# A change to a kernel

A Trainium2 kernel in raw Bass for eight cores. Each change is traced through the code before it is run; then its result is given, and at the end why.

## The inputs

From the reference program:

~~~python
D_MODEL = 1024
BATCH = 1
SEQ = 512
DEPTH = 1
N_META = 16
MLA_HEADS = 8
QK_NOPE_DIM = 128
QK_ROPE_DIM = 64
V_HEAD_DIM = 128
Q_LORA_RANK = 384
KV_LORA_RANK = 256
ROPE_THETA = 10000.0
Q_BLOCK = 128
SOFTMAX_SCALE = (QK_NOPE_DIM + QK_ROPE_DIM) ** -0.5
D_ATTN = MLA_HEADS * V_HEAD_DIM
SSM_HEADS = 16
SSM_HEAD_DIM = 64
SSM_GROUPS = 2
HEADS_PER_GROUP = SSM_HEADS // SSM_GROUPS
SSM_STATE = 128
SSM_CONV = 4
CHUNK = 128
D_SSM = SSM_HEADS * SSM_HEAD_DIM
D_XBC = D_SSM + 2 * SSM_GROUPS * SSM_STATE
D_MIX = D_ATTN + D_SSM
D_FF = 2816
FFN_CONV = 3
EPS = 1e-6
IN_SPLITS = (Q_LORA_RANK, KV_LORA_RANK, QK_ROPE_DIM, D_SSM, D_XBC, SSM_HEADS)
D_IN = sum(IN_SPLITS)
kernel_name = 'hymba_mla_ssd_convffn_layer'
_drawn_inputs = setup_inputs
def setup_inputs(seed: int = 0) -> dict:
    key = jax.random.key(seed)
    ks = jax.random.split(key, 26)
    f32 = jnp.float32
    def nrm(k, shape, scale):
        return scale * jax.random.normal(k, shape, f32)
    def gain(k, n):
        return 1.0 + 0.05 * jax.random.normal(k, (DEPTH, n), f32)
    dt0 = jnp.exp(jax.random.uniform(ks[17], (DEPTH, SSM_HEADS), f32, math.log(1e-3), math.log(1e-1)))
    return {
        'x': nrm(ks[0], (BATCH, SEQ, D_MODEL), 1.0),
        'meta_tokens': nrm(ks[1], (N_META, D_MODEL), 1.0),
        'norm_mix_pre': gain(ks[2], D_MODEL),
        'norm_mix_post': gain(ks[3], D_MODEL),
        'norm_ffn_pre': gain(ks[4], D_MODEL),
        'norm_ffn_post': gain(ks[5], D_MODEL),
        'w_in': nrm(ks[6], (DEPTH, D_MODEL, D_IN), D_MODEL ** -0.5),
        'q_a_norm': gain(ks[7], Q_LORA_RANK),
        'w_uq': nrm(ks[8], (DEPTH, Q_LORA_RANK, MLA_HEADS, QK_NOPE_DIM + QK_ROPE_DIM), Q_LORA_RANK ** -0.5),
        'kv_a_norm': gain(ks[9], KV_LORA_RANK),
        'w_ukv': nrm(ks[10], (DEPTH, KV_LORA_RANK, MLA_HEADS, QK_NOPE_DIM + V_HEAD_DIM), KV_LORA_RANK ** -0.5),
        'attn_out_norm': gain(ks[11], D_ATTN),
        'ssm_conv_w': nrm(ks[12], (DEPTH, SSM_CONV, D_XBC), SSM_CONV ** -0.5),
        'ssm_conv_b': nrm(ks[13], (DEPTH, D_XBC), 0.02),
        'ssm_dt_bias': dt0 + jnp.log(-jnp.expm1(-dt0)),
        'ssm_A_log': jnp.log(jax.random.uniform(ks[14], (DEPTH, SSM_HEADS), f32, 1.0, 16.0)),
        'ssm_D': 1.0 + 0.1 * jax.random.normal(ks[15], (DEPTH, SSM_HEADS), f32),
        'ssm_norm': gain(ks[16], D_SSM),
        'w_out': nrm(ks[18], (DEPTH, D_MIX, D_MODEL), D_MIX ** -0.5),
        'w_up': nrm(ks[19], (DEPTH, D_MODEL, 2 * D_FF), D_MODEL ** -0.5),
        'ffn_conv_w': nrm(ks[20], (DEPTH, FFN_CONV, 2 * D_FF), FFN_CONV ** -0.5),
        'ffn_conv_b': nrm(ks[21], (DEPTH, 2 * D_FF), 0.02),
        'w_down': nrm(ks[22], (DEPTH, D_FF, D_MODEL), D_FF ** -0.5),
    }
def setup_inputs(seed=0):
    import zlib
    import numpy as np
    out = dict(_drawn_inputs(seed))
    spreads = {}
    factors = {'ssm_conv_b': 3.247, 'ffn_conv_b': 3.312}
    for name, (base, spread) in spreads.items():
        noise = np.random.default_rng([zlib.crc32(name.encode()), seed]).standard_normal(out[name].shape)
        drawn = base * np.exp(spread * noise) if base else spread * noise
        out[name] = __import__('jax').numpy.asarray(drawn.astype(out[name].dtype))
    for name, factor in factors.items():
        out[name] = (out[name] * factor).astype(out[name].dtype)
    return out
~~~

## The kernel

This version passes the check below. Parts that the changes do not touch are left out, as marked.

~~~python
from contextlib import ExitStack
import concourse.bass as bass
import numpy as np
from concourse import mybir
F32 = mybir.dt.float32
F32R = mybir.dt.float32r
BF16 = mybir.dt.bfloat16
ALU = mybir.AluOpType
ACT = mybir.ActivationFunctionType
AX = mybir.AxisListType
P = 128
BANK = 512
CORES = 8
D, SEQ, META = 1024, 512, 16
TOK = META + SEQ
OWN = SEQ // CORES
HALO = 2
WIN = OWN + HALO
W0 = TOK - WIN
HALF = TOK // 2
KD = D // P
HEADS, NOPE, ROPE, DV = 8, 128, 64, 128
R_Q, R_KV = 384, 256
KQ, KKV = R_Q // P, R_KV // P
SCALE = float(NOPE + ROPE) ** -0.5
SH, SP, GROUPS, STATE, TAPS = 16, 64, 2, 128, 4
D_SSM = SH * SP
XT = D_SSM // P
HG = SH // GROUPS
GC = HG * SP
CT = XT + 2 * GROUPS
PAST = 4
KEYT = PAST + 1
D_FF, FTAPS = 2816, 3
KF = D_FF // P
CF = 2 * KF
UPC = KF // 2
ROWS = HEADS * WIN
RT = 5
RW = 106
CWIN = 70
EPS = 1e-6
NEG = -1e30
V_PRE = 0
V_QA = V_PRE + KD
V_KVA = V_QA + KQ
V_ATT = V_KVA + KKV
V_SN = V_ATT + HEADS
V_FF = V_SN + XT
V_CW = V_FF + KD
V_CB = V_CW + TAPS * CT
V_FW = V_CB + CT
V_FB = V_FW + FTAPS * CF
V_DTB = V_FB + CF
V_AL = V_DTB + 1
V_VALID = V_AL + 1
NV = V_VALID + PAST
STREAM = (
# ... lines 59 to 61 left out
    + [("B0", D, True), ("B1", D, True)]
    + [("C0", D, True), ("C1", D, True)]
    + [(f"uq{i}", min(2, 9 - 2 * i) * BANK, False) for i in range(5)]
    + [(f"uk{i}", 4 * R_KV, False) for i in range(2)]
    + [(f"z{k}", D, False) for k in range(KD)]
    + [(f"uv{i}", 4 * KKV * DV, False) for i in range(2)]
    + [(f"xs{m}", D, True) for m in range(XT)]
    + [(f"out{k}", D, False) for k in range(2 * KD)]
    + [(f"up{i}", D, False) for i in range(4 * UPC)]
    + [(f"dn{j}", D, False) for j in range(KF)]
)
AT = {name: i for i, (name, _, _) in enumerate(STREAM)}
SPLITS = [name for name, _, split in STREAM if split]
SPLIT_AT = {name: j for j, name in enumerate(SPLITS)}
SLOTS = 9
PARTS = 6
EXTRA = 14
FFN = AT["up0"]
LEAD = 4
def slot_at(i):
    if i < FFN:
        return i % SLOTS
    if i < FFN + EXTRA:
        return SLOTS + i - FFN
    turn = (i - FFN - EXTRA) % (SLOTS + EXTRA)
    return (FFN + turn) % SLOTS if turn < SLOTS else turn
def part_at(j):
    return j % PARTS
def before(place, i):
    return [b for b in range(i) if place(b) == place(i)]
def ahead(last, lead):
    last = min(last, len(SPLITS) - 1)
    return max(j for j in range(len(SPLITS)) if j <= last or AT[SPLITS[j]] <= AT[SPLITS[last]] + lead)
def layer(nc, x_t, x_win, weights, vectors, skip, gains, cos, sin, rope_win, score_mask, y_t):
    with ExitStack() as ctx:
        def sem(name):
            return ctx.enter_context(nc.semaphore(name))
        top = [(nc.sbuf_base + 63) // 64 * 64]
        def size(shape, dt):
            n = 4 if dt != BF16 else 2
            for s in shape[1:]:
                n *= s
            return n
        def fixed(name, shape, dt=F32):
            t = nc.alloc_sbuf_tensor_at(name, shape, dt, offset=top[0])
            top[0] += (size(shape, dt) + 63) // 64 * 64
            return t
        TB = 4 * TOK
# ... lines 110 to 115 left out
        after = fixed("after", [P, P])
# ... lines 117 to 154 left out
        POOL = 28
        def at(name, shape, off, dt=F32):
            assert off * TB + size(shape, dt) <= POOL * TB, name
            return nc.alloc_sbuf_tensor_at(name, shape, dt, offset=pool0 + int(off * TB))
# ... lines 159 to 193 left out
        mask32 = at("score_mask_32", [WIN, TOK], 23)
        attn_t = at("attn_t", [P, HEADS, WIN], 0)
        sq = [at(f"window_square_{i}", [P, KD, WIN], (1, 3)[i]) for i in range(2)]
        yg = at("y_gated", [P, XT, WIN], 2)
        ssm_t = at("ssm_t", [P, XT, WIN], 4)
        mix_n = at("mix_n", [P, KD, WIN], 1)
        x2g = at("x2_by_gain", [P, KD, WIN], 2)
        gain_b = at("gain_last", [P, D], 5)
        acs_mov = at("acs_moving", [WIN, SH, WIN], 0)
        dec = at("decay", [WIN, SH, WIN], 26)
        skip_d = at("skip_diagonal", [WIN, SH, WIN], 7)
        xs_tok = at("xs_tok", [WIN, D_SSM], 18)
        state = at("state", [P, D_SSM], 20)
        off = [o_x]
        def late(name, shape, dt=F32):
            t = nc.alloc_sbuf_tensor_at(name, shape, dt, offset=off[0])
            off[0] += (size(shape, dt) + 63) // 64 * 64
            assert off[0] <= o_x_end
            return t
# ... lines 213 to 232 left out
        ps = ctx.enter_context(nc.psum_tensor("ps", [P, 8, BANK], F32))
# ... lines 234 to 238 left out
        s_used = sem("block_multiplied")
# ... lines 240 to 259 left out
        s_kvhi, s_kvlo, s_kthi, s_ktlo = sem("kv_hi"), sem("kv_lo"), sem("kv_tok_hi"), sem("kv_tok_lo")
        s_plo = sem("probs_lo")
        s_S, s_max, s_exp, s_P, s_T, s_pt = (
            sem(n) for n in ("scores_ready", "max_ready", "exps_ready", "probs_ready", "probs_turned", "probs_t"))
        s_ztanh, s_zs = sem("z_tanh"), sem("z_silu")
        s_ol, s_olc = sem("o_lat_done"), sem("o_lat_copied")
        s_xg, s_gpost = sem("x_window_normed"), sem("gain_post")
        s_osq, s_ocopy, s_osum, s_oss, s_rat, s_at = (
            sem(n) for n in ("o_squared", "o_copied", "o_squares_added", "o_square_sums", "rstd_attn", "attn_t"))
        s_conv, s_tanh, s_silu = sem("conv_done"), sem("conv_tanh"), sem("silu_ready")
        s_bturn, s_btok = sem("b_turned"), sem("b_tok_ready")
        s_xturn, s_xw_tok, s_xdte, s_st = (
            sem(n) for n in ("xs_turned", "xs_tok_copied", "xs_weighted", "state_done"))
# ... lines 273 to 278 left out
        s_mixsq, s_mixss, s_ysq2, s_yb = (
            sem(n) for n in ("mix_squared", "mix_square_sums", "y_half_squared", "y_bias"))
# ... lines 281 to 285 left out
        def slot_of(name):
            return slot_at(AT[name]), len(before(slot_at, AT[name]))
        def landed(name):
            slot, n = slot_of(name)
            return s_land[slot], 16 * (n + 1)
        def used(name):
            return s_used, AT[name] + 1
        def block_of(name):
            return ring[slot_of(name)[0]][:, 0:STREAM[AT[name]][1]]
        def lower_of(name):
            return wlo[slot_of(name)[0]][:, 0:STREAM[AT[name]][1]]
        def pair(b, r=P, w=HALF):
            return ps[0:r, 2 * b:2 * b + 2, 0:w]
        def two(ap):
            return ap.rearrange("p (a b) -> p a b", a=2)
        def rows(r):
            return min(RW, ROWS - RW * r)
        def key_rows(t):
            return P if t < PAST else TOK - PAST * P
        WHOLE = ((0, HALF), (HALF, TOK))
        TILES = [("kd", 80, WHOLE), ("kv0", P, WHOLE), ("kv1", P, WHOLE), ("B0", P, WHOLE), ("B1", P, WHOLE),
                 ("C0", P, ((TOK - CWIN, TOK),)), ("C1", P, ((TOK - CWIN, TOK),))] + \
                [(f"xs{m}", P, WHOLE) for m in range(XT)]
        TILE = {name: n for n, (name, _, _) in enumerate(TILES)}
        CONVS = ["B0", "B1", "C0", "C1"] + [f"xs{m}" for m in range(XT)]
        CONV_CH = {"B0": XT, "B1": XT + 1, "C0": XT + 2, "C1": XT + 3} | {f"xs{m}": m for m in range(XT)}
        ST_SSQ, ST_RQ, ST_NM, ST_DEN, ST_RDEN, ST_LAST, ST_EPS = 0, 2, 4, 10, 16, 42, 60
        eps = stat[:, ST_EPS:ST_EPS + 1]
        def col(c, n=P):
            return stat[0:n, c:c + 1]
        block = ctx.enter_context(nc.Block())
        @block.sync
        def _(sp):
            def load(i):
                name, n, _ = STREAM[i]
                slot = slot_at(i)
                if before(slot_at, i):
                    sp.wait_ge(s_used, before(slot_at, i)[-1] + 1)
                sp.dma_start(ring[slot][:, 0:n], weights[name]).then_inc(s_land[slot], 16)
            sp.dma_start(vec[:, :], vectors).then_inc(s_vec, 16)
# ... lines 326 to 330 left out
            sp.dma_start(mask32[:, :], score_mask).then_inc(s_tab, 16)
            sp.dma_start(cos_t[:, :], cos).then_inc(s_tab, 16)
            sp.dma_start(sin_t[:, :], sin).then_inc(s_tab, 16)
            sp.dma_start(rope_q[:, :, :], rope_win).then_inc(s_tab, 16)
            sp.dma_start(skip_b[:, :], skip.broadcast_to([WIN, SH])).then_inc(s_tab, 16)
            sp.dma_start(gpost_rows[:, :], gains[0:1, :].rearrange("a (t p) -> (a t) p", p=P)).then_inc(s_tab, 16)
            for i in range(2, AT["out0"]):
                load(i)
            sp.wait_ge(*used("uv1"))
            for e in range(6):
                load(AT[f"up{e}"])
            sp.dma_start(gain_b[:, :], gains[1:2, :].broadcast_to([P, D])).then_inc(s_gain, 16)
            for i in range(AT["out0"], AT["out4"]):
                load(i)
            sp.wait_ge(s_M, 1)
            load(AT["up6"])
            for i in range(AT["out4"], AT["out8"]):
                load(i)
            sp.wait_ge(s_yps, GROUPS)
            for e in range(7, 10):
                load(AT[f"up{e}"])
            for i in range(AT["out8"], AT["up0"]):
                load(i)
            for e in range(10, EXTRA):
                load(AT[f"up{e}"])
            for i in range(AT[f"up{EXTRA}"], len(STREAM)):
                load(i)
            for half in range(2):
# ... lines 359 to 365 left out
            def step(ins):
                ins.then_inc(s_pool, 1)
                n[0] += 1
            def done():
                pool.wait_ge(s_pool, n[0])
# ... lines 371 to 399 left out
        def _(act):
            sc = nc.scalar
            n = [0]
            def step(ins):
                ins.then_inc(s_act, 1)
                n[0] += 1
            def done():
                act.wait_ge(s_act, n[0])
            made = [0]
            def upper_upto(last, lead=LEAD):
                while made[0] <= ahead(last, lead):
                    j = made[0]
                    made[0] += 1
                    w = STREAM[AT[SPLITS[j]]][1]
                    act.wait_ge(*landed(SPLITS[j]))
                    if before(part_at, j):
                        act.wait_ge(s_used, AT[SPLITS[before(part_at, j)[-1]]] + 1)
                    sc.activation(whi[part_at(j)][:, 0:w], block_of(SPLITS[j]), ACT.Copy).then_inc(s_hi, 1)
            def rstd(dst, src, scale, signal=None, r=P):
                step(sc.activation(dst, src, ACT.Ln, scale=scale, bias=eps[0:r]))
                done()
                ins = sc.activation(dst, dst, ACT.Exp, scale=-0.5)
                if signal is None:
                    step(ins)
                else:
                    ins.then_inc(signal, 1)
            def rstd_of_parts(dst, last, bias, bias_ready, squared, signal):
                act.wait_ge(*bias_ready)
                act.wait_ge(*squared)
                step(sc.activation(dst, last, ACT.Ln, scale=1.0 / D, bias=bias))
                done()
                sc.activation(dst, dst, ACT.Exp, scale=-0.5).then_inc(signal, 1)
# ... lines 432 to 489 left out
            def tanh_of(name, w=TOK):
                i = CONVS.index(name)
                act.wait_ge(s_conv, i + 1)
                if i:
                    act.wait_ge(s_silu, i)
                sc.activation(tanh_c[:, 0:w], conv[i % 2][:, 0:w], ACT.Tanh).then_inc(s_tanh, 1)
# ... lines 496 to 509 left out
            for b in range(2):
                act.wait_ge(*used(f"uq{2 * b + 2}"))
                sc.activation(q_rows[:, b * BANK:(b + 1) * BANK], ps[0:WIN, 4 + b, :], ACT.Copy).then_inc(s_qrc, 1)
            act.wait_ge(s_qturn, 1)
            sc.activation(two(qpe[:, :]), pair(3, ROPE), ACT.Copy).then_inc(s_uqc, 1)
            for b in range(2):
                act.wait_ge(s_qturn, b + 2)
                sc.activation(qnope[:, b * HALF:(b + 1) * HALF], ps[:, 4 + b, 0:HALF], ACT.Copy).then_inc(s_uqc, 1)
            tanh_of("C0", WIN)
            tanh_of("C1", WIN)
            act.wait_ge(*used("uk1"))
            sc.activation(two(qlat[:, 1, :]), pair(3), ACT.Copy).then_inc(s_qlc, 1)
            act.wait_ge(s_qlc, KKV)
            for ct in range(KKV):
# ... lines 524 to 527 left out
            def turned(r):
                act.wait_ge(s_T, r + 1)
                w = rows(r)
                step(sc.activation(probs_t[:, 0:PAST, RW * r:RW * r + w],
                                   ps[:, 4, 0:PAST * w].rearrange("p (t q) -> p t q", q=w), ACT.Copy))
                sc.activation(probs_t[0:TOK - PAST * P, PAST, RW * r:RW * r + w], ps[0:TOK - PAST * P, 5, 0:w],
                              ACT.Copy).then_inc(s_pt, 1)
            for r in range(RT + 1):
# ... lines 536 to 549 left out
                if r == 1:
                    act.wait_ge(s_kvtok, 1)
                    sc.activation(kv_tok_hi[:, 0:PAST, :], kv_tok[:, 0:PAST, :], ACT.Copy).then_inc(s_kthi, 1)
                    sc.activation(kv_tok_hi[0:TOK - PAST * P, PAST, :], kv_tok[0:TOK - PAST * P, PAST, :], ACT.Copy)\
                        .then_inc(s_kthi, 1)
            act.wait_ge(*used("z7"))
            sc.activation(zs[:, :, :].rearrange("p (a t) q -> p a (t q)", a=2), pair(3), ACT.Tanh, scale=0.5).then_inc(s_ztanh, 1)
            sc.preload_act_table_set("natural_log_exp_and_others")
            for ct in range(KKV):
                for h in range(2):
                    act.wait_ge(s_ol, 2 * ct + h + 1)
                    sc.activation(o_lat[:, ct, h * HALF:(h + 1) * HALF], ps[:, 2 * ct + h, 0:HALF], ACT.Copy)\
                        .then_inc(s_olc, 1)
            act.wait_ge(*used("uv1"))
            sc.activation(sq[0][:, :, :].rearrange("p (a h) q -> p a (h q)", a=2), pair(2), ACT.Square).then_inc(s_osq, 1)
            upper_upto(SPLIT_AT["xs3"], 0)
            act.wait_ge(s_oss, 1)
            step(sc.activation(rstd_w[:, 0, :], ps[:, 6, 0:WIN], ACT.Ln, scale=1.0 / D, bias=eps))
            done()
            sc.activation(rstd_w[:, 0, :], rstd_w[:, 0, :], ACT.Exp, scale=-0.5).then_inc(s_rat, 1)
            sc.preload_act_table(ACT.Tanh)
            def xs_copies(m):
                act.wait_ge(s_xturn, m + 1)
                sc.activation(xs_tok[:, m * P:(m + 1) * P], ps[0:WIN, 5, 0:P], ACT.Copy).then_inc(s_xw_tok, 1)
            def state_copy(d):
                act.wait_ge(s_st, d + 1)
                sc.activation(state[:, 2 * d * P:2 * (d + 1) * P], ps[:, 6, 0:2 * P], ACT.Copy).then_inc(s_stc, 1)
            def square_y(g):
                act.wait_ge(s_yg, g + 1)
                t = slice(4 * g, 4 * g + 4)
                sc.activation(sq[1][:, t, :], yg[:, t, :], ACT.Square).then_inc(s_ysq, 1)
            for m in range(XT + 2):
                if m < XT:
                    upper_upto(SPLIT_AT["xs0"] + min(XT - 1, m + 3), 0)
                    tanh_of(f"xs{m}")
                if m == 0:
                    act.wait_ge(s_bturn, 1)
                    sc.activation(b_tok[:, :, 0:STATE], ps[:, 4, :].rearrange("p (t c) -> p t c", c=P), ACT.Copy)\
                        .then_inc(s_btok, 1)
                    act.wait_ge(s_bturn, 2)
                    sc.activation(b_tok[:, :, STATE:], ps[:, 5, :].rearrange("p (t c) -> p t c", c=P), ACT.Copy)\
                        .then_inc(s_btok, 1)
                if 1 <= m <= XT:
                    xs_copies(m - 1)
                if m >= 3 and m % 2:
                    state_copy((m - 3) // 2)
                if m == XT - 1:
                    square_y(0)
            sc.preload_act_table_set("natural_log_exp_and_others")
            square_y(1)
            for g in range(GROUPS):
                act.wait_ge(s_yss, g + 1)
                step(sc.activation(rstd_w[:, g, :], ps[:, g, 0:WIN], ACT.Ln, scale=1.0 / GC, bias=eps))
                done()
                sc.activation(rstd_w[:, g, :], rstd_w[:, g, :], ACT.Exp, scale=-0.5).then_inc(s_ry, 1)
            act.wait_ge(*used(f"out{2 * KD - 1}"))
            for half in range(2):
                t = slice(4 * half, 4 * half + 4)
                sc.activation(sq[1][:, t, :].rearrange("p t q -> p (t q)"), ps[:, 2 + half, 0:4 * WIN], ACT.Square)\
                    .then_inc(s_mixsq, 1)
            act.wait_ge(s_mixss, 1)
            step(sc.activation(sums[:, :], ps[:, 4, 0:WIN], ACT.Ln, scale=1.0 / D, bias=eps))
            done()
            sc.activation(sums[:, :], sums[:, :], ACT.Exp, scale=-0.5).then_inc(s_rpost, 1)
            for half in range(2):
                t = slice(4 * half, 4 * half + 4)
                act.wait_ge(s_h1, half + 1)
                sc.activation(sq[1][:, t, :], h1[:, t, :], ACT.Square).then_inc(s_h1sq, 1)
            act.wait_ge(s_h1ss, 1)
            step(sc.activation(rstd_w[:, 0, :], ps[:, 5, 0:WIN], ACT.Ln, scale=1.0 / D, bias=eps))
# ... lines 620 to 622 left out
            def value_tap(b):
                act.wait_ge(*used(f"up{4 * b + 3}"))
                if b >= 2:
                    act.wait_ge(s_actf, b - 1)
                w, bias = V_FW + 2 * CF + KF + 2 * b, V_FB + KF + 2 * b
                sc.activation(cv[b % 2][:, 2, :], ps[:, 2 + b % 2, 2:2 + OWN], ACT.Identity, scale=vec[:, w:w + 1],
                              bias=vec[:, bias:bias + 1]).then_inc(s_vtap, 1)
# ... lines 630 to 638 left out
            done()
            act.wait_ge(*used(f"dn{KF - 1}"))
            for half in range(2):
                if half:
                    act.wait_ge(s_ygain, 1)
                sc.activation(junk[0:OWN, half * BANK:(half + 1) * BANK], ps[half * OWN:(half + 1) * OWN, half, :],
                              ACT.Square, accum_out=col(ST_LAST + half, OWN)).then_inc(s_ysq2, 1)
            rstd_of_parts(col(ST_LAST + 4, OWN), col(ST_LAST + 1, OWN), col(ST_LAST + 3, OWN), (s_yb, 1), (s_ysq2, 2),
                          s_rlast)
        @block.vector
        def _(dve):
            ve = nc.vector
            n = [0]
            def step(ins):
                ins.then_inc(s_dve, 1)
                n[0] += 1
            def done():
                dve.wait_ge(s_dve, n[0])
            made = [0]
            def lower_upto(last, lead=LEAD):
                while made[0] <= ahead(last, lead):
                    j = made[0]
                    made[0] += 1
                    w = STREAM[AT[SPLITS[j]]][1]
                    dve.wait_ge(s_hi, j + 1)
                    ve.tensor_tensor(lower_of(SPLITS[j]), block_of(SPLITS[j]),
                                     whi[part_at(j)][:, 0:w].bitcast(F32), ALU.subtract).then_inc(s_lo, 1)
            def bias_of(dst, src, squared, signal):
                dve.wait_ge(squared, 1)
                ve.tensor_scalar(dst, src, 1.0 / D, EPS, ALU.mult, ALU.add).then_inc(signal, 1)
            def heads(ap, e=SP):
                return ap.rearrange("p (h e) -> p h e", e=e)
            def over_l(ap):
                return ap.unsqueeze(2).broadcast_to([WIN, SH, WIN])
            def over_h(ap):
                return ap.unsqueeze(1).broadcast_to([WIN, SH, WIN])
# ... lines 675 to 722 left out
            def convolve(name):
                i, b = CONVS.index(name), CONVS.index(name) % 2
                c = CONV_CH[name]
                window = name[0] == "C"
                src = ps[:, 2 * (TILE[name] % 2), 0:CWIN] if window else pair(TILE[name] % 2)
                w, o = (WIN, CWIN - WIN - TAPS + 1) if window else (TOK, 0)
                dst = xpad[b][:, 0:CWIN] if window else two(xpad[b][:, TAPS - 1:TAPS - 1 + TOK])
                scale = rstd_b[:, TOK - CWIN:TOK] if window else two(rstd_b[:, :])
                if i >= 2:
                    dve.wait_ge(s_conv, i - 1)
                if window:
                    dve.wait_ge(s_cturn, int(name[1]) + 1)
                else:
                    dve.wait_ge(*used(name))
                ve.tensor_tensor(dst, src, scale, ALU.mult).then_inc(s_evac, 1)
                if name == "xs0":
                    step(ve.memset(xpad[b][:, 0:TAPS - 1], 0.0))
                    done()
                if name == "xs1":
                    step(ve.memset(xpad[b][:, 0:TAPS - 1], 0.0))
                    done()
                dve.wait_ge(s_evac, TILE[name] + 1)
                if i >= 2:
                    dve.wait_ge(s_silu, i - 1)
                if i - 2 >= CONVS.index("xs0"):
                    dve.wait_ge(s_xturn, i - 2 - CONVS.index("xs0") + 1)
                cvt = conv[b][:, 0:w]
                def tap(t):
                    return vech[:, t * CT + c:t * CT + c + 1]
                step(ve.tensor_scalar(cvt, xpad[b][:, o + TAPS - 1:o + TAPS - 1 + w], tap(TAPS - 1), tap(TAPS),
                                      ALU.mult, ALU.add))
                for t in range(TAPS - 1):
                    done()
                    ins = ve.scalar_tensor_tensor(cvt, xpad[b][:, o + t:o + t + w], tap(t), cvt, ALU.mult, ALU.add)
                    if t < TAPS - 2:
                        step(ins)
                    else:
                        ins.then_inc(s_conv, 1)
            def silu(name):
                i = CONVS.index(name)
                w = WIN if name[0] == "C" else TOK
                dst = {"B": b_t, "C": c_t}[name[0]][:, int(name[1]), :] if name[0] in "BC" else conv[i % 2][:, :]
                dve.wait_ge(s_tanh, i + 1)
                ve.scalar_tensor_tensor(dst, tanh_c[:, 0:w], 1.0, conv[i % 2][:, 0:w], ALU.add, ALU.mult)\
                    .then_inc(s_silu, 1)
# ... lines 768 to 786 left out
            def turned_by(table, half=None):
                t = rope_q[:, table, :] if half is None else rope_q[:, table, half]
                return t.unsqueeze(1).broadcast_to([WIN, HEADS, t.shape[-1]])
# ... lines 790 to 816 left out
            def probs_lower(r):
                dve.wait_ge(s_pt, r + 1)
                w, k = rows(r), TOK - PAST * P
                q = slice(RW * r, RW * r + w)
                ve.tensor_tensor(probs_lo[:, :, q], ps[:, 4, 0:PAST * w].rearrange("p (t q) -> p t q", q=w),
                                 probs_t[:, 0:PAST, q].bitcast(F32), ALU.subtract).then_inc(s_plo, 1)
                ve.tensor_tensor(probs_lo_end[:, q], ps[0:k, 5, 0:w], probs_t[0:k, PAST, q].bitcast(F32), ALU.subtract)\
                    .then_inc(s_plo, 1)
# ... lines 825 to 862 left out
            ve.scalar_tensor_tensor(zs[:, :, :].rearrange("p (a t) q -> p a (t q)", a=2),
                                    zs[:, :, :].rearrange("p (a t) q -> p a (t q)", a=2), 1.0, pair(3),
                                    ALU.add, ALU.mult).then_inc(s_zs, 1)
            dve.wait_ge(s_osq, 1)
            ve.tensor_tensor(attn_t[:, :, :].rearrange("p (a h) q -> p a h q", a=2),
                             pair(2).rearrange("p a (h q) -> p a h q", q=WIN),
                             vec[:, V_ATT:V_ATT + HEADS].rearrange("p (a h) -> p a h", a=2).unsqueeze(3)
                             .broadcast_to([P, 2, HEADS // 2, WIN]), ALU.mult).then_inc(s_ocopy, 1)
            ve.tensor_reduce(sums[:, :], sq[0][:, :, :].rearrange("p h q -> p q h"), AX.X, ALU.add).then_inc(s_osum, 1)
            lower_upto(SPLIT_AT["xs3"], 0)
            def over_tiles(ap, n):
                return ap.unsqueeze(1).broadcast_to([P, n, WIN])
            def gate_y(g):
                t = slice(4 * g, 4 * g + 4)
                dve.wait_ge(s_yps, g + 1)
                dve.wait_ge(s_zs, 1)
                ve.scalar_tensor_tensor(yg[:, t, :].rearrange("p t q -> p (t q)"), zs[:, t, :].rearrange("p t q -> p (t q)"),
                                        0.5, ps[:, 7 - g, 0:4 * WIN], ALU.mult, ALU.mult).then_inc(s_yg, 1)
            def weigh(m):
                dve.wait_ge(s_xturn, m + 1)
                if m >= 4:
                    dve.wait_ge(s_st, m // 2 - 1)
                w = w_st[:, :, 2 * m:2 * m + 2].unsqueeze(3).broadcast_to([P, PAST, 2, SP])
                ve.tensor_tensor(xdte[m // 2 % 2][:, :, m % 2 * P:(m % 2 + 1) * P].rearrange("p t (h e) -> p t h e", e=SP),
                                 ps[:, 4, :].rearrange("p (t h e) -> p t h e", h=2, e=SP), w, ALU.mult)\
                    .then_inc(s_xdte, 1)
            dve.wait_ge(s_wst, 1)
            for m in range(XT + 1):
                if m < XT:
                    lower_upto(SPLIT_AT["xs0"] + min(XT - 1, m + 3), 0)
                    convolve(f"xs{m}")
                    if m == 1:
                        dve.wait_ge(s_rat, 1)
                        dve.wait_ge(s_ocopy, 1)
                        ve.tensor_tensor(attn_t[:, :, :], attn_t[:, :, :], over_tiles(rstd_w[:, 0, :], HEADS), ALU.mult)\
                            .then_inc(s_at, 1)
                    silu(f"xs{m}")
                if m:
                    weigh(m - 1)
                if m == 3:
                    dve.wait_ge(s_cb, 1)
                    dve.wait_ge(s_dec2, 1)
                    ve.tensor_tensor(dec[:, :, :].rearrange("p (g h) l -> p g h l", g=GROUPS),
                                     dec[:, :, :].rearrange("p (g h) l -> p g h l", g=GROUPS),
                                     ps[0:WIN, 7, 0:GROUPS * WIN].rearrange("p (g l) -> p g l", l=WIN).unsqueeze(2)
                                     .broadcast_to([WIN, GROUPS, HG, WIN]), ALU.mult).then_inc(s_decm, 1)
                if m == 2:
                    ve.tensor_tensor(skip_d[:, :, :], over_h(ident[0:WIN, 0:WIN]), over_l(skip_b[:, :]), ALU.mult)\
                        .then_inc(s_skipd, 1)
                if m == 4:
                    dve.wait_ge(s_skipd, 1)
                    dve.wait_ge(s_decm, 1)
                    ve.tensor_tensor(dec[:, :, :], dec[:, :, :], skip_d[:, :, :], ALU.add).then_inc(s_M, 1)
                if m == XT - 1:
                    gate_y(0)
            gate_y(1)
            for g in range(GROUPS):
                t = slice(4 * g, 4 * g + 4)
                dve.wait_ge(s_ysq, g + 1)
                ve.tensor_tensor(yg[:, t, :], yg[:, t, :],
                                 vec[:, V_SN + 4 * g:V_SN + 4 * g + 4].unsqueeze(2).broadcast_to([P, 4, WIN]), ALU.mult)\
                    .then_inc(s_ygain0, 1)
            for g in range(GROUPS):
                t = slice(4 * g, 4 * g + 4)
                dve.wait_ge(s_ry, g + 1)
                dve.wait_ge(s_ygain0, g + 1)
                ve.tensor_tensor(ssm_t[:, t, :], yg[:, t, :], over_tiles(rstd_w[:, g, :], 4), ALU.mult).then_inc(s_ssm, 1)
            dve.wait_ge(s_gpost, 1)
            for half in range(2):
                t = slice(4 * half, 4 * half + 4)
                dve.wait_ge(s_mixsq, half + 1)
                step(ve.tensor_tensor(mix_n[:, t, :], ps[:, 2 + half, 0:4 * WIN].rearrange("p (t q) -> p t q", q=WIN),
                                      gpost[:, t].unsqueeze(2).broadcast_to([P, 4, WIN]), ALU.mult))
            dve.wait_ge(s_rpost, 1)
            done()
            for half in range(2):
                t = slice(4 * half, 4 * half + 4)
                step(ve.tensor_tensor(mix_n[:, t, :], mix_n[:, t, :], over_tiles(sums[:, :], 4), ALU.mult))
                done()
                ve.tensor_tensor(h1[:, t, :], mix_n[:, t, :], xw[:, t, :], ALU.add).then_inc(s_h1, 1)
            dve.wait_ge(s_h1, 2)
            step(ve.tensor_tensor(x2g[:, :, :], h1[:, :, :], vec[:, V_FF:V_FF + KD].unsqueeze(2).broadcast_to([P, KD, WIN]),
# ... lines 945 to 950 left out
            def ffn_chunk(b):
                dve.wait_ge(*used(f"up{4 * b + 3}"))
                if b >= 2:
                    dve.wait_ge(s_actf, b - 1)
# ... lines 955 to 976 left out
            def gate(b):
                dst, out = cv[b % 2], act[:, 2 * b:2 * b + 2, :]
                dve.wait_ge(s_fth, b + 1)
                dve.wait_ge(s_fconv, b + 1)
                step(ve.scalar_tensor_tensor(out, th[b % 2][:, :, :], 1.0, dst[:, 0:2, :], ALU.add, ALU.mult))
                done()
                ve.tensor_tensor(out, out, dst[:, 2:4, :], ALU.mult).then_inc(s_actf, 1)
            for b in range(UPC):
                ffn_chunk(b)
                gate(b)
            dve.wait_ge(*used(f"dn{KF - 1}"))
            dve.wait_ge(s_gain, 16)
            for half in (1, 0):
# ... lines 990 to 1001 left out
        def _(pe):
            mm = nc.tensor.matmul
            def split_ready(name):
                j = SPLIT_AT[name]
                pe.wait_ge(s_lo, j + 1)
                return whi[part_at(j)], lower_of(name)
            def turn(out_ap, in_ap, k):
                return nc.tensor.transpose(out_ap, in_ap, ident[0:k, 0:k])
# ... lines 1010 to 1023 left out
            def rows_by(outs, x_hi, x_lo, hi, lo, cols, first, last):
                for out, w in zip(outs, cols):
                    mm(out, x_hi, hi[:, w], start=first, stop=False)
                    mm(out, x_lo, hi[:, w], start=False, stop=False)
                    ins = mm(out, x_hi, lo[:, w], start=False, stop=last)
                return ins
            HALVES = (slice(0, BANK), slice(BANK, 2 * BANK))
# ... lines 1031 to 1143 left out
            def scores(r):
                q = slice(RW * r, RW * r + rows(r))
                for h, (c0, c1) in enumerate(WHOLE):
                    out = ps[0:rows(r), 2 * ((r + 1) % 2) + h, 0:HALF]
                    for ct in range(KKV):
                        mm(out, qlat_hi[:, ct, q], kv_hi[:, ct, c0:c1], start=ct == 0, stop=False)
                        mm(out, qlat_hi[:, ct, q], kv_lo[:, ct, c0:c1], start=False, stop=False)
                        mm(out, qlat_lo[:, ct, q], kv_hi[:, ct, c0:c1], start=False, stop=False)
                    mm(out, qpe[:, q], kpe_t[:, c0:c1], start=False, stop=False)
                    ins = mm(out, pick_bf[:, q], mask_bf[:, c0:c1], start=False, stop=True)
                ins.then_inc(s_S, 1)
            def turn_probs(r):
                w = rows(r)
                for t in range(KEYT):
                    k = key_rows(t)
                    out = ps[:, 4, t * w:(t + 1) * w] if t < PAST else ps[0:k, 5, 0:w]
                    ins = turn(out, probs[r % 2][0:w, t * P:t * P + k], w)
                ins.then_inc(s_T, 1)
            H = P // 2
            def by_channels(bank, w, moving, first, last):
                for t in range(KD):
                    for half in range(2):
                        w0 = t * P + half * H
                        ins = mm(ps[half * H:(half + 1) * H, bank + t // 4, t % 4 * WIN:(t % 4 + 1) * WIN], w[:, w0:w0 + H],
                                 moving, start=first and t % 4 == 0, stop=last and t % 4 == 3)
                return ins
            def z_cols(k):
                pe.wait_ge(*landed(f"z{k}"))
                by_channels(6, block_of(f"z{k}"), xg[:, k, :], k == 0, k == KD - 1).then_inc(s_used, 1)
# ... lines 1173 to 1215 left out
            for i in range(2):
# ... lines 1217 to 1219 left out
                for hh in range(4):
                    h = 4 * i + hh
                    for ct in range(KKV):
                        o = (hh * KKV + ct) * DV
                        for half in range(2):
                            ins = mm(ps[half * H:(half + 1) * H, 4 + i, hh * WIN:(hh + 1) * WIN], w[:, o + half * H:o + half * H + H],
                                     o_lat[:, ct, h * WIN:(h + 1) * WIN], start=ct == 0 and hh == 0,
                                     stop=ct == KKV - 1 and hh == 3)
                ins.then_inc(s_used, 1)
            def turn_values(m):
                pe.wait_ge(s_silu, CONVS.index(f"xs{m}") + 1)
                if m:
                    pe.wait_ge(s_xdte, m)
                    pe.wait_ge(s_xw_tok, m)
                else:
                    pe.wait_ge(s_btok, GROUPS)
                x = conv[CONVS.index(f"xs{m}") % 2]
                for t in range(PAST):
                    turn(ps[:, 4, t * P:(t + 1) * P], x[:, t * P:(t + 1) * P], P)
                turn(ps[0:WIN, 5, 0:P], x[:, win], P).then_inc(s_xturn, 1)
            def past_state(d):
                pe.wait_ge(s_xdte, 2 * d + 2)
                pe.wait_ge(*((s_stc, d) if d else (s_at, 1)))
                g = d // (XT // 2 // GROUPS)
                for t in range(PAST):
                    ins = mm(ps[:, 6, 0:2 * P], b_tok[:, t, g * STATE:(g + 1) * STATE], xdte[d % 2][:, t, :],
                             start=t == 0, stop=t == PAST - 1)
                ins.then_inc(s_st, 1)
            def out_cols(k, moving):
                pe.wait_ge(*landed(f"out{k}"))
                by_channels(2, block_of(f"out{k}"), moving, k == 0, k == 2 * KD - 1).then_inc(s_used, 1)
            def y_cols(g):
                pe.wait_ge(s_stc, (g + 1) * (XT // 2 // GROUPS))
                pe.wait_ge(s_M, 1)
                pe.wait_ge(s_ctw, 1)
                pe.wait_ge(s_xw_tok, (g + 1) * (XT // GROUPS))
                for t in range(4):
                    for part in range(2):
                        for half in range(2):
                            h = g * HG + 2 * t + half
                            out = ps[half * H:(half + 1) * H, 7 - g, t * WIN:(t + 1) * WIN]
                            if part == 0:
                                mm(out, state[:, h * SP:(h + 1) * SP], ctw[:, h, :], start=t == 0, stop=False)
                            else:
                                ins = mm(out, xs_tok[:, h * SP:(h + 1) * SP], dec[:, h, :], start=False, stop=t == 3)
                ins.then_inc(s_yps, 1)
            def y_sums(g):
                pe.wait_ge(s_ysq, g + 1)
                for t in range(4):
                    ins = mm(ps[:, g, 0:WIN], ones[:, :], sq[1][:, 4 * g + t, :], start=t == 0, stop=t == 3)
                ins.then_inc(s_yss, 1)
            for m in range(XT):
                if m < 2:
                    pe.wait_ge(s_olc, 2 * KKV)
                else:
                    pe.wait_ge(s_evac, TILE[f"xs{m}"] - 1)
                tile(f"xs{m}")
                if m == 0:
                    pe.wait_ge(s_osum, 1)
                    pe.wait_ge(s_zs, 1)
                    mm(ps[:, 6, 0:WIN], ones[:, :], sums[:, :], start=True, stop=True).then_inc(s_oss, 1)
                    pe.wait_ge(s_ocopy, 1)
                    for g in range(GROUPS):
                        for t in range(PAST):
                            ins = turn(ps[:, 4 + g, t * P:(t + 1) * P], b_t[:, g, t * P:(t + 1) * P], P)
                        ins.then_inc(s_bturn, 1)
                if m == 2:
                    pe.wait_ge(s_zs, 1)
                    for g in range(GROUPS):
                        ins = mm(ps[0:WIN, 7, g * WIN:(g + 1) * WIN], b_t[:, g, win], c_t[:, g, :], start=True, stop=True)
                    ins.then_inc(s_cb, 1)
                if m:
                    turn_values(m - 1)
                if m >= 3 and m % 2:
                    past_state((m - 3) // 2)
                if m == XT - 1:
                    y_cols(0)
            pe.wait_ge(s_at, 1)
            pe.wait_ge(s_evac, TILE["xs6"] + 1)
            for k in range(3):
                out_cols(k, attn_t[:, k, :])
            turn_values(XT - 1)
            for k in range(3, 5):
                out_cols(k, attn_t[:, k, :])
            past_state(XT // 2 - 1)
            out_cols(5, attn_t[:, 5, :])
            y_cols(1)
            pe.wait_ge(s_evac, TILE["xs7"] + 1)
            y_sums(0)
            out_cols(6, attn_t[:, 6, :])
            y_sums(1)
            out_cols(7, attn_t[:, 7, :])
            for k in range(KD):
                if k % 4 == 0:
                    pe.wait_ge(s_ssm, k // 4 + 1)
                out_cols(KD + k, ssm_t[:, k, :])
            def window_sums(bank, squared, signal):
                for t in range(KD):
                    if t % 4 == 0:
                        pe.wait_ge(squared, t // 4 + 1)
                    ins = mm(ps[:, bank, 0:WIN], ones[:, :], sq[1][:, t, :], start=t == 0, stop=t == KD - 1)
                ins.then_inc(signal, 1)
            window_sums(4, s_mixsq, s_mixss)
            window_sums(5, s_h1sq, s_h1ss)
            for c in range(UPC):
# ... lines 1325 to 1330 left out
                for i in range(4):
# ... lines 1332 to 1335 left out
                    for kk in range(2):
                        k = 2 * i + kk
                        for t in range(4):
                            for half in range(2):
                                w0 = kk * BANK + t * P + half * H
                                ins = mm(ps[half * H:(half + 1) * H, (6, 2)[t // 2] + c % 2, t % 2 * WIN:(t % 2 + 1) * WIN],
                                         w[:, w0:w0 + H], x2t[:, k, :], start=k == 0 and t % 2 == 0,
                                         stop=k == KD - 1 and t % 2 == 1)
                    ins.then_inc(s_used, 1)
            def down(j):
                pe.wait_ge(s_actf, j // 2 + 1)
                pe.wait_ge(*landed(f"dn{j}"))
                w = block_of(f"dn{j}")
                for half in range(2):
                    ins = mm(ps[half * OWN:(half + 1) * OWN, half, :], act[:, j, :], w[:, HALVES[half]], start=j == 0,
                             stop=j == KF - 1)
                ins.then_inc(s_used, 1)
            for j in range(KF):
                down(j)
def rope_tables(dim, theta=10000.0):
    f = np.float32
    inv = (f(theta) ** (-np.arange(0, dim, 2, dtype=f) / f(dim))).astype(f)
    ang = inv[:, None] * np.arange(TOK, dtype=f)[None, :]
    c, s = np.cos(ang).astype(f), np.sin(ang).astype(f)
    return np.concatenate([c, c]), np.concatenate([-s, s])
def columns(v):
    return np.ascontiguousarray(v).reshape(-1, P).T
def k_tiles(w):
    return w.reshape(w.shape[0] // P, P, w.shape[1]).transpose(1, 0, 2)
# ... lines 1365 to 1399 left out
def kernel(x, meta_tokens, norm_mix_pre, norm_mix_post, norm_ffn_pre, norm_ffn_post, w_in, q_a_norm, w_uq, kv_a_norm,
# ... lines 1401 to 1439 left out
    dram = {name: nc.dram_tensor(name, a.shape, F32, kind="ExternalInput").ap() for name, a in maps[0].items()}
    y = nc.dram_tensor("y_own_d", (OWN, D), F32, kind="ExternalOutput").ap()
# ... lines 1442 to 1446 left out
~~~

## The check

Each version is built for the chip and then run in the instruction-level simulator with its race detector on. The run must end, and the outputs must be finite and agree with the reference within bounds. A version can fail by a data race, a semaphore race, a deadlock, NaN or inf, wrong values, a read of memory that it has not written, or a refusal by the build. The simulator fills memory that was never written with NaN and refuses most reads of bytes that still belong to an earlier tile.

## Change 1, to the kernel above

~~~diff
--- before.py
+++ after.py
@@ -65,8 +65,10 @@
     + [(f"uk{i}", 4 * R_KV, False) for i in range(2)]
     + [(f"z{k}", D, False) for k in range(KD)]
     + [(f"uv{i}", 4 * KKV * DV, False) for i in range(2)]
-    + [(f"xs{m}", D, True) for m in range(XT)]
-    + [(f"out{k}", D, False) for k in range(2 * KD)]
+    + [(f"xs{m}", D, True) for m in range(4)]
+    + [(f"out{k}", D, False) for k in range(KD)]
+    + [(f"xs{m}", D, True) for m in range(4, XT)]
+    + [(f"out{k}", D, False) for k in range(KD, 2 * KD)]
     + [(f"up{i}", D, False) for i in range(4 * UPC)]
     + [(f"dn{j}", D, False) for j in range(KF)]
 )
@@ -197,6 +199,7 @@
         yg = at("y_gated", [P, XT, WIN], 2)
         ssm_t = at("ssm_t", [P, XT, WIN], 4)
         mix_n = at("mix_n", [P, KD, WIN], 1)
+        mix_a = at("mix_of_attention", [P, KD, WIN], 11)
         x2g = at("x2_by_gain", [P, KD, WIN], 2)
         gain_b = at("gain_last", [P, D], 5)
         acs_mov = at("acs_moving", [WIN, SH, WIN], 0)
@@ -263,6 +266,7 @@
             sem(n) for n in ("scores_ready", "max_ready", "exps_ready", "probs_ready", "probs_turned", "probs_t"))
         s_ztanh, s_zs = sem("z_tanh"), sem("z_silu")
         s_ol, s_olc = sem("o_lat_done"), sem("o_lat_copied")
+        s_mixac, s_mixt = sem("mix_attention_copied"), sem("mix_added")
         s_xg, s_gpost = sem("x_window_normed"), sem("gain_post")
         s_osq, s_ocopy, s_osum, s_oss, s_rat, s_at = (
             sem(n) for n in ("o_squared", "o_copied", "o_squares_added", "o_square_sums", "rstd_attn", "attn_t"))
@@ -334,22 +338,22 @@
             sp.dma_start(rope_q[:, :, :], rope_win).then_inc(s_tab, 16)
             sp.dma_start(skip_b[:, :], skip.broadcast_to([WIN, SH])).then_inc(s_tab, 16)
             sp.dma_start(gpost_rows[:, :], gains[0:1, :].rearrange("a (t p) -> (a t) p", p=P)).then_inc(s_tab, 16)
-            for i in range(2, AT["out0"]):
+            for i in range(2, AT["out4"]):
                 load(i)
             sp.wait_ge(*used("uv1"))
             for e in range(6):
                 load(AT[f"up{e}"])
             sp.dma_start(gain_b[:, :], gains[1:2, :].broadcast_to([P, D])).then_inc(s_gain, 16)
-            for i in range(AT["out0"], AT["out4"]):
+            for i in range(AT["out4"], AT["out10"]):
                 load(i)
             sp.wait_ge(s_M, 1)
             load(AT["up6"])
-            for i in range(AT["out4"], AT["out8"]):
+            for i in range(AT["out10"], AT["out14"]):
                 load(i)
             sp.wait_ge(s_yps, GROUPS)
             for e in range(7, 10):
                 load(AT[f"up{e}"])
-            for i in range(AT["out8"], AT["up0"]):
+            for i in range(AT["out14"], AT["up0"]):
                 load(i)
             for e in range(10, EXTRA):
                 load(AT[f"up{e}"])
@@ -591,6 +595,9 @@
                         .then_inc(s_btok, 1)
                 if 1 <= m <= XT:
                     xs_copies(m - 1)
+                if m == 3:
+                    act.wait_ge(*used("out7"))
+                    sc.activation(mix_a[:, :, :].rearrange("p (a t) q -> p a (t q)", a=2), pair(3), ACT.Copy).then_inc(s_mixac, 1)
                 if m >= 3 and m % 2:
                     state_copy((m - 3) // 2)
                 if m == XT - 1:
@@ -602,11 +609,10 @@
                 step(sc.activation(rstd_w[:, g, :], ps[:, g, 0:WIN], ACT.Ln, scale=1.0 / GC, bias=eps))
                 done()
                 sc.activation(rstd_w[:, g, :], rstd_w[:, g, :], ACT.Exp, scale=-0.5).then_inc(s_ry, 1)
-            act.wait_ge(*used(f"out{2 * KD - 1}"))
             for half in range(2):
                 t = slice(4 * half, 4 * half + 4)
-                sc.activation(sq[1][:, t, :].rearrange("p t q -> p (t q)"), ps[:, 2 + half, 0:4 * WIN], ACT.Square)\
-                    .then_inc(s_mixsq, 1)
+                act.wait_ge(s_mixt, half + 1)
+                sc.activation(sq[1][:, t, :], mix_n[:, t, :], ACT.Square).then_inc(s_mixsq, 1)
             act.wait_ge(s_mixss, 1)
             step(sc.activation(sums[:, :], ps[:, 4, 0:WIN], ACT.Ln, scale=1.0 / D, bias=eps))
             done()
@@ -899,7 +905,7 @@
                     silu(f"xs{m}")
                 if m:
                     weigh(m - 1)
-                if m == 3:
+                if m == 4:
                     dve.wait_ge(s_cb, 1)
                     dve.wait_ge(s_dec2, 1)
                     ve.tensor_tensor(dec[:, :, :].rearrange("p (g h) l -> p g h l", g=GROUPS),
@@ -909,7 +915,7 @@
                 if m == 2:
                     ve.tensor_tensor(skip_d[:, :, :], over_h(ident[0:WIN, 0:WIN]), over_l(skip_b[:, :]), ALU.mult)\
                         .then_inc(s_skipd, 1)
-                if m == 4:
+                if m == 5:
                     dve.wait_ge(s_skipd, 1)
                     dve.wait_ge(s_decm, 1)
                     ve.tensor_tensor(dec[:, :, :], dec[:, :, :], skip_d[:, :, :], ALU.add).then_inc(s_M, 1)
@@ -930,8 +936,14 @@
             dve.wait_ge(s_gpost, 1)
             for half in range(2):
                 t = slice(4 * half, 4 * half + 4)
+                dve.wait_ge(*used(f"out{2 * KD - 1}"))
+                dve.wait_ge(s_mixac, 1)
+                ve.tensor_tensor(mix_n[:, t, :], ps[:, 2 + half, 0:4 * WIN].rearrange("p (t q) -> p t q", q=WIN),
+                                 mix_a[:, t, :], ALU.add).then_inc(s_mixt, 1)
+            for half in range(2):
+                t = slice(4 * half, 4 * half + 4)
                 dve.wait_ge(s_mixsq, half + 1)
-                step(ve.tensor_tensor(mix_n[:, t, :], ps[:, 2 + half, 0:4 * WIN].rearrange("p (t q) -> p t q", q=WIN),
+                step(ve.tensor_tensor(mix_n[:, t, :], mix_n[:, t, :],
                                       gpost[:, t].unsqueeze(2).broadcast_to([P, 4, WIN]), ALU.mult))
             dve.wait_ge(s_rpost, 1)
             done()
@@ -1247,7 +1259,8 @@
                 ins.then_inc(s_st, 1)
             def out_cols(k, moving):
                 pe.wait_ge(*landed(f"out{k}"))
-                by_channels(2, block_of(f"out{k}"), moving, k == 0, k == 2 * KD - 1).then_inc(s_used, 1)
+                ins = by_channels(2 if k >= KD else 6, block_of(f"out{k}"), moving, k % KD == 0, k % KD == KD - 1)
+                ins.then_inc(s_used, 1)
             def y_cols(g):
                 pe.wait_ge(s_stc, (g + 1) * (XT // 2 // GROUPS))
                 pe.wait_ge(s_M, 1)
@@ -1283,32 +1296,28 @@
                         for t in range(PAST):
                             ins = turn(ps[:, 4 + g, t * P:(t + 1) * P], b_t[:, g, t * P:(t + 1) * P], P)
                         ins.then_inc(s_bturn, 1)
-                if m == 2:
-                    pe.wait_ge(s_zs, 1)
+                if m == 3:
+                    pe.wait_ge(s_mixac, 1)
                     for g in range(GROUPS):
                         ins = mm(ps[0:WIN, 7, g * WIN:(g + 1) * WIN], b_t[:, g, win], c_t[:, g, :], start=True, stop=True)
                     ins.then_inc(s_cb, 1)
                 if m:
                     turn_values(m - 1)
+                if m == 2:
+                    pe.wait_ge(s_at, 1)
+                    for k in range(KD):
+                        out_cols(k, attn_t[:, k, :])
                 if m >= 3 and m % 2:
                     past_state((m - 3) // 2)
                 if m == XT - 1:
                     y_cols(0)
-            pe.wait_ge(s_at, 1)
             pe.wait_ge(s_evac, TILE["xs6"] + 1)
-            for k in range(3):
-                out_cols(k, attn_t[:, k, :])
             turn_values(XT - 1)
-            for k in range(3, 5):
-                out_cols(k, attn_t[:, k, :])
             past_state(XT // 2 - 1)
-            out_cols(5, attn_t[:, 5, :])
             y_cols(1)
             pe.wait_ge(s_evac, TILE["xs7"] + 1)
             y_sums(0)
-            out_cols(6, attn_t[:, 6, :])
             y_sums(1)
-            out_cols(7, attn_t[:, 7, :])
             for k in range(KD):
                 if k % 4 == 0:
                     pe.wait_ge(s_ssm, k // 4 + 1)
~~~

### Trace

**Step 1, the hunks.**
1. `STREAM`: order becomes xs0-3, out0-7, xs4-7, out8-15. This moves `AT`, the ring slots and the `used` thresholds.
2. `mix_a`: new [P, 8, 66] F32 buffer at pool offset 11.
3. New semaphores `s_mixac` and `s_mixt`.
4. SP: the load ranges are now cut at out4, out10 and out14.
5. ACT, m == 3: waits for `used("out7")` and copies `pair(3)` (banks 6, 7) to `mix_a`.
6. ACT: the mix squares now read `mix_n` after `s_mixt`; the `used("out15")` wait is gone.
7. DVE: the `dec` multiply moves to m == 4, and the `dec` add to m == 5.
8. DVE: adds PSUM banks 2, 3 and `mix_a` into `mix_n`, then applies the gain in place.
9. PE `out_cols`: k < 8 goes to banks 6, 7; k >= 8 goes to banks 2, 3; start and stop follow k % 8.
10. PE loop: the `s_cb` matmuls move to m == 3 behind `s_mixac`; out0-7 run at m == 2 behind `s_at`; the later out0-7 calls are removed.

**Step 2, the new indices.** Let X = `AT["xs0"]`. Then xs0..xs3 are X..X+3, out0..out7 are X+4..X+11, xs4..xs7 are X+12..X+15, and out8 is X+16. All are below `FFN`, so `slot_at` is `i % 9`, and the previous holder of a slot is i-9. `load(i)` waits for `s_used >= i-9+1`:
- out5 (X+9) waits for X+1, out6 for X+2, out7 (X+11) for X+3.
- xs4 (X+12) follows xs3 (X+3) and waits for X+4.
- xs5 waits for X+5 and xs6 for X+6.

Before the change xs4 was X+4 and waited only for X-4, a z block.

**Step 3, the order in which PE consumes blocks.** `used(name)` is `AT[name] + 1`, which presumes use in stream order. The loop gives tile xs0, xs1, xs2, then out0..out7 (the m == 2 block), and only then tile xs3. The stream has xs3 ahead of out0. After xs2 the count is X+3, and the increment to X+4 comes from out0. DVE's `dve.wait_ge(*used("xs3"))` in `convolve("xs3")` could therefore be met by out0, before banks 0, 1 hold xs3 (TILE 10, pair 0). The wait no longer means what its reader needs. Whether the run gets that far is traced next.

**Step 4, who needs xs4 and when.** At each m, ACT calls `upper_upto(SPLIT_AT["xs0"] + min(XT - 1, m + 3), 0)`, and DVE calls `lower_upto` with the same target. With lead 0, `ahead(last, 0)` gives exactly `last`, because `AT` still rises along `SPLITS`.
- m = 0: the target is xs3, already made by the calls before the loop.
- m = 1: the target is xs4. ACT executes `act.wait_ge(*landed("xs4"))` before `tanh_of("xs1")`. DVE executes `dve.wait_ge(s_hi, j + 1)` for xs4 before `convolve("xs1")`.

So both engines need xs4 in SBUF before either does anything for xs1.

**Step 5, does SP ever issue the xs4 load?** SP goes in order through out3, `used("uv1")`, up0-5, the gain row, then out4 onwards. `used("uv1")` is X, reached before the xs tiles. Running the rest:
- PE m = 0: tile xs0, count X+1. out5 can load.
- PE m = 1: `s_olc` is already met; tile xs1, count X+2. out6 can load. `turn_values(0)` needs silu xs0, which DVE and ACT produce at m = 0 with xs3 as the highest target, so it passes.
- PE m = 2: the wait is `s_evac >= TILE["xs2"] - 1` = 8, met by the evacuation of xs0 (TILE 7). Tile xs2, count X+3. out7 can load.
- xs4 needs X+4. SP stands at this wait.

**Step 6, can PE supply X+4?** After tile xs2, PE enters `turn_values(1)`, whose first wait is `s_silu >= CONVS.index("xs1") + 1`. That increment comes from DVE's `silu("xs1")` at m = 1, behind `lower_upto` to xs4. DVE has not passed it. Behind that, PE would also meet `pe.wait_ge(s_at, 1)`, and `s_at` is incremented by DVE in the `m == 1` branch, after `convolve("xs1")`. Both are behind the same wait. The next `s_used` increment in PE order is out0's, after both waits.

**Step 7, closing the cycle.** SP waits for `s_used` X+4 from PE. PE waits for `s_silu` of xs1 from DVE. DVE waits for `s_hi` of xs4 from ACT. ACT waits for `landed("xs4")` from SP. Could another load of xs4 exist? The range `AT["out4"]` to `AT["out10"]` holds it once and no other range covers it. Could `tile` add an extra count? Its body is left out, but one increment per block is what every `used` threshold relies on, and the passing thresholds fix it. Could the `whi` part be the obstacle instead? xs4's part predecessor is six entries back in `SPLITS`, C1, used long before; that wait closes.

**Step 8, the remaining places.**
- Banks 6, 7: `s_oss` in bank 6 is read by ACT's Ln before `s_rat`, and `s_at` follows `s_rat`, so out0 writes after that read. `zs` reads `pair(3)` before `s_zs`, and PE has waited for it at m == 0.
- The first `past_state` and the `s_cb` matmuls would write banks 6, 7 after PE's `s_mixac` wait at m == 3, which covers the ACT copy.
- `s_cb` before the DVE multiply at m == 4, and `s_M` at m == 5 before PE's `y_cols(0)` at m == 7: no cycle.
- `mix_a` is 2112 bytes, equal to one unit TB of 4*528. Who else holds unit 11 at that time lies in omitted lines and cannot be judged.
- In-place `mix_n` gain: `s_mixsq` follows the ACT read and `s_mixt`, so both earlier accesses are covered.
- xs4's DMA could also overwrite xs3's ring slot after out0's increment. Like Step 3, it lies beyond the stop.

**Step 9, weighing.** Two faults come from the new order. The misread `used("xs3")` needs PE to reach out0. The four-engine wait over xs4 is met earlier, at m = 1 for ACT and DVE, and holds on every schedule because each wait sits in program order on its engine. The forecast is a run that stops with SP, PE, DVE and ACT waiting on each other.

Verdict before the run: it deadlocks (chance of passing: 2 in 100).

### Result

The version deadlocked.

~~~text
DeadlockException: Deadlock detected!
simulate(): machine quiescent with 6 timeline(s) still parked — deadlock:
  Core 0: DVE waits for ACT, ACT waits for SP, SP waits for PE, PE waits for DVE.
  Core 0: DVE is stuck at I-1123 (TensorTensor, kernel.py:670): upper_ready (Sem138) is 15 and must be >= 16. ACT I-696 (Activation, kernel.py:421) would add 1, but comes 1 instruction after I-695, where ACT is stuck; 3 more instructions would add to it.
  Core 0: ACT is stuck at I-695 (EventSemaphore, just before kernel.py:421): block_landed_4 (Sem118) is 64 and must be >= 80. SP I-311 (DMACopy, kernel.py:328) would add 16, but SP is stuck at it; 3 more instructions would add to it.
  Core 0: SP is stuck at I-311 (DMACopy, kernel.py:328): block_multiplied (Sem137) is 31 and must be >= 32. PE I-2541 (Matmult, kernel.py:1179) would add 1, but comes 22 instructions after I-2518, where PE is stuck; 86 more instructions would add to it.
  Core 0: PE is stuck at I-2518 (EventSemaphore, just before kernel.py:1021): silu_ready (Sem212) is 5 and must be >= 6. DVE I-1142 (TensorScalarPtr, kernel.py:772) would add 1, but comes 11 instructions after I-1123, where DVE is stuck; 6 more instructions would add to it.
  Core 0: PL is stuck at I-4067 (EventSemaphore, just after kernel.py:402): barrier_Pool_Activation_PE_DVE_SP_gather (Sem96) is 0 and must be >= 4. ACT I-4058 (Drain, just after kernel.py:435) would add 1, but comes 91 instructions after I-695, where ACT is stuck; 3 more instructions would add to it.
~~~

## Trying a fix

Step 7 found this ring: DVE lacks `upper_ready` 16, ACT `block_landed_4` 80, SP `block_multiplied` 32, PE `silu_ready` 6. The repair must ask for xs4 one tile later, multiply xs3 before out0 (Step 3), and turn tile 2 before PE waits for `s_mixac`.

~~~diff
--- before.py
+++ after.py
@@ -585,5 +585,5 @@
             for m in range(XT + 2):
                 if m < XT:
-                    upper_upto(SPLIT_AT["xs0"] + min(XT - 1, m + 3), 0)
+                    upper_upto(SPLIT_AT["xs0"] + min(XT - 1, m + 2), 0)
                     tanh_of(f"xs{m}")
                 if m == 0:
@@ -896,5 +896,5 @@
             for m in range(XT + 1):
                 if m < XT:
-                    lower_upto(SPLIT_AT["xs0"] + min(XT - 1, m + 3), 0)
+                    lower_upto(SPLIT_AT["xs0"] + min(XT - 1, m + 2), 0)
                     convolve(f"xs{m}")
                     if m == 1:
@@ -1297,15 +1297,14 @@
                             ins = turn(ps[:, 4 + g, t * P:(t + 1) * P], b_t[:, g, t * P:(t + 1) * P], P)
                         ins.then_inc(s_bturn, 1)
+                if m:
+                    turn_values(m - 1)
                 if m == 3:
+                    pe.wait_ge(s_at, 1)
+                    for k in range(KD):
+                        out_cols(k, attn_t[:, k, :])
                     pe.wait_ge(s_mixac, 1)
                     for g in range(GROUPS):
                         ins = mm(ps[0:WIN, 7, g * WIN:(g + 1) * WIN], b_t[:, g, win], c_t[:, g, :], start=True, stop=True)
                     ins.then_inc(s_cb, 1)
-                if m:
-                    turn_values(m - 1)
-                if m == 2:
-                    pe.wait_ge(s_at, 1)
-                    for k in range(KD):
-                        out_cols(k, attn_t[:, k, :])
                 if m >= 3 and m % 2:
                     past_state((m - 3) // 2)
~~~

At m = 2 ACT and DVE ask for xs4, while PE can already multiply xs3; xs5 then needs only out0. ACT's `xs_copies(2)` precedes its `mix_a` copy and needs `turn_values(2)`, so the old PE order hid a second deadlock, also closed here. Counts follow the stream again. The main risk is `mix_a` at pool unit 11: its other holders, perhaps early `up` blocks, are in left-out lines, and a race there would show only now. Chance of passing: 62 in 100.

The patched version passed the check.

The patched version passed; it was not run on a chip. It cures the ring and keeps out0-7 ahead of xs4, but asks for xs4 to xs7 one trip later and runs out0-7 after tile xs3. No hunk was tested alone. "must" is too strong: ACT's `mix_a` copy could precede `xs_copies(2)` instead of a later wait on PE. The forecast's `up` blocks were a guess; no race at unit 11 showed.

## Why change 1 failed

The rule comes from `load(i)`: a block lands only after the previous holder of its ring slot has been multiplied, so no engine may ask for it ahead of work on which that multiplication waits. Before the change, xs4 needed `s_used` at 24, which a z block supplied before any xs tile. After it, xs4 needed 32, which PE could supply only behind `turn_values(1)`, while ACT and DVE asked for xs4 before the work on xs1 that this call waits for.

The second rule concerns `mix_a`: PE's wait for `s_mixac` has to follow `turn_values(2)`, because ACT runs `xs_copies(2)` before the copy.

A chip would hang too: the waits are in the program, and the Trainium skill's page on debugging hangs lists unsatisfiable semaphore waits as a cause.

The trace in hindsight. The forecast of the deadlock was right, and Steps 4 to 6 decided it.

Step 7 is false where it says that xs4's predecessor is "six entries back in `SPLITS`, C1": C1 is five back and C0 is six. The doubt still closes, since ACT stands at the landing wait. Step 7 also rested on the left-out body of `tile`; the count of 31 after three tiles agrees with one increment per block.

Step 3's fault, the early `used("xs3")`, was not reached in the failing run. The patched version multiplies xs3 before out0, so the count follows the stream. Step 8 left open who else holds unit 11; `mix_a` stayed there and the check reported no conflict.

Steps 8 and 9 missed a further cycle, also not reached: at m == 3 PE waits for `s_mixac` before `turn_values(2)`, while ACT needs `s_xturn` >= 3 from that call before it makes the copy. Step 8's "no cycle" for `s_cb` is therefore false, since the `s_cb` matmuls stand behind that wait, and Step 9's count of two faults is too low. The patched version runs `turn_values(2)` and out0-7 first.

To carry over. When blocks are inserted into a ring's stream, recompute for each later block which use frees its slot, and check that no engine asks for that block before doing work that the freeing matmul waits for. Check too that the stream order is still the order of multiplication wherever a wait uses a block's index as a count.
